# A change to a kernel

A Trainium2 kernel in raw Bass. Each change is traced through the code before it is run; then its result is given, and at the end why.

## The inputs

From the reference program:

~~~python
D_MODEL = 1024
BATCH = 1
SEQ = 512
DEPTH = 2
N_MIXERS = 2
ROPE_THETA = 500000.0
RMS_EPS = 1e-6
Q_BLOCK = 128
MLA_HEADS = 16
MLA_NOPE = 128
MLA_ROPE = 64
MLA_V = 128
MLA_QK = MLA_NOPE + MLA_ROPE
MLA_Q_LORA = 384
MLA_KV_LORA = 256
MLA_IN = MLA_Q_LORA + MLA_KV_LORA + MLA_ROPE + MLA_HEADS * MLA_V
NSA_HEADS = 16
NSA_GROUPS = 4
NSA_HPG = NSA_HEADS // NSA_GROUPS
NSA_DK = 96
NSA_DV = 64
NSA_ROT = NSA_DK // 4
CMP_LEN = 32
CMP_STRIDE = 16
SEL_LEN = 64
N_SELECT = 16
WINDOW = 512
NSA_Q_BLOCK = 64
SEL_FORCE = 1e4
NSA_SIZES = (NSA_HEADS * NSA_DK,
             NSA_GROUPS * NSA_DK, NSA_GROUPS * NSA_DV,
             NSA_GROUPS * NSA_DK, NSA_GROUPS * NSA_DV,
             NSA_GROUPS * NSA_DK, NSA_GROUPS * NSA_DV,
             3 * NSA_HEADS, NSA_HEADS * NSA_DV)
NSA_IN = sum(NSA_SIZES)
kernel_name = "hybrid_mla_nsa_gated_trunk"
_drawn_inputs = setup_inputs
def setup_inputs(seed: int = 0) -> dict:
    key = jax.random.key(seed)
    k = jax.random.split(key, 24)
    n_mla = (DEPTH + N_MIXERS - 1) // N_MIXERS
    n_nsa = (DEPTH + N_MIXERS - 2) // N_MIXERS
    def dense(kk, shape):
        return jax.random.normal(kk, shape, jnp.float32) * shape[-2] ** -0.5
    def gain(kk, shape):
        return 1.0 + 0.05 * jax.random.normal(kk, shape, jnp.float32)
    x = jax.random.normal(k[0], (BATCH, SEQ, D_MODEL), jnp.float32)
    offsets = jax.random.randint(k[1], (BATCH, 1), 0, 1024, dtype=jnp.int32)
    positions = offsets + jnp.arange(SEQ, dtype=jnp.int32)[None, :]
    return {
        "x": x,
        "positions": positions,
        "norm_g": gain(k[2], (DEPTH, D_MODEL)),
        "mla_w_in": dense(k[3], (n_mla, D_MODEL, MLA_IN)),
        "mla_g_cq": gain(k[4], (n_mla, MLA_Q_LORA)),
        "mla_w_uq": dense(k[5], (n_mla, MLA_Q_LORA, MLA_HEADS * MLA_QK)),
        "mla_g_ckv": gain(k[6], (n_mla, MLA_KV_LORA)),
        "mla_w_ukv": dense(k[7], (n_mla, MLA_KV_LORA, MLA_HEADS * (MLA_NOPE + MLA_V))),
        "mla_g_q": gain(k[8], (n_mla, MLA_QK)),
        "mla_g_k": gain(k[9], (n_mla, MLA_QK)),
        "mla_w_out": dense(k[10], (n_mla, MLA_HEADS * MLA_V, D_MODEL)),
        "nsa_w_in": dense(k[11], (n_nsa, D_MODEL, NSA_IN)),
        "nsa_g_q": gain(k[12], (n_nsa, NSA_DK)),
        "nsa_g_k": gain(k[13], (n_nsa, 3, NSA_DK)),
        "nsa_pe_k": 0.02 * jax.random.normal(k[14], (n_nsa, CMP_LEN, NSA_DK), jnp.float32),
        "nsa_w1_k": dense(k[15], (n_nsa, CMP_LEN * NSA_DK, NSA_DK)),
        "nsa_w2_k": dense(k[16], (n_nsa, NSA_DK, NSA_DK)),
        "nsa_pe_v": 0.02 * jax.random.normal(k[17], (n_nsa, CMP_LEN, NSA_DV), jnp.float32),
        "nsa_w1_v": dense(k[18], (n_nsa, CMP_LEN * NSA_DV, NSA_DV)),
        "nsa_w2_v": dense(k[19], (n_nsa, NSA_DV, NSA_DV)),
        "nsa_w_out": dense(k[20], (n_nsa, NSA_HEADS * NSA_DV, D_MODEL)),
    }
def setup_inputs(seed=0):
    import zlib
    import numpy as np
    out = dict(_drawn_inputs(seed))
    spreads = {}
    factors = {'norm_g': 3.798,
     'mla_g_cq': 8.0,
     'mla_g_ckv': 7.961,
     'mla_g_q': 8.0,
     'mla_g_k': 8.0,
     'nsa_g_q': 8.0,
     'nsa_g_k': 8.0,
     'nsa_pe_k': 8.0,
     'nsa_pe_v': 64.0}
    for name, (base, spread) in spreads.items():
        noise = np.random.default_rng([zlib.crc32(name.encode()), seed]).standard_normal(out[name].shape)
        drawn = base * np.exp(spread * noise) if base else spread * noise
        out[name] = __import__('jax').numpy.asarray(drawn.astype(out[name].dtype))
    for name, factor in factors.items():
        out[name] = (out[name] * factor).astype(out[name].dtype)
    return out
~~~

## The kernel

This version passes the check below. Parts that the changes do not touch are left out, as marked.

~~~python
from contextlib import ExitStack
import numpy as np
import concourse.bass as bass
from concourse import mybir
F32 = mybir.dt.float32
F32R = mybir.dt.float32r
BF16 = mybir.dt.bfloat16
I32 = mybir.dt.int32
ACT = mybir.ActivationFunctionType
ALU = mybir.AluOpType
AX = mybir.AxisListType
P = 128
SEQ, DM = 512, 1024
NT = SEQ // P
# ... lines 15 to 17 left out
FLOOR = -1e20
H = 16
NOPE, ROPE, DV0 = 128, 64, 128
QK = NOPE + ROPE
HQK = QK // 2
# ... lines 23 to 27 left out
WQ, WKV = QK, NOPE + DV0
G, HPG, DK, DV = 4, 4, 96, 64
# ... lines 30 to 32 left out
NCMP = (SEQ - LCMP) // STRIDE + 1
NC = 32
QW = H * DK
# ... lines 36 to 39 left out
FREQS = HALF0 + HALF1
# ... lines 41 to 49 left out
        self.eng, self.sem, self.n, self.base = eng, sem, 0, 0
    def link(self, ins):
        ins.then_inc(self.sem, 1)
        self.n += 1
        self.eng.wait_ge(self.sem, self.base + self.n)
    def enter(self, i, steps):
        self.start, self.steps = self.base + self.n, steps
        self.base, self.n = self.start + i * steps, 0
    def leave(self, trips):
        assert self.n == self.steps, (self.n, self.steps)
        self.base, self.n = self.start + trips * self.steps, 0
def mm3(nc, out, a, b, start, stop):
    nc.tensor.matmul(out, a[0], b[0], start=start, stop=False)
    nc.tensor.matmul(out, a[0], b[1], start=False, stop=False)
    return nc.tensor.matmul(out, a[1], b[0], start=False, stop=stop)
def trunk(nc, x, positions, inv_freq, norm_g, mla_w_in, mla_g_cq, mla_w_uq, mla_g_ckv, mla_w_ukv,
          mla_g_q, mla_g_k, mla_w_out, nsa_w_in, nsa_g_q, nsa_g_k, nsa_pe_k, nsa_w1_k, nsa_w2_k,
          nsa_pe_v, nsa_w1_v, nsa_w2_v, nsa_w_out, out):
    with ExitStack() as whole:
        names = set()
        def sem(name):
            assert name not in names
            names.add(name)
            return whole.enter_context(nc.semaphore(name))
        def sb(ctx, name, shape, dt=F32):
            return ctx.enter_context(nc.sbuf_tensor(name, shape, dt))
        keep = lambda name, shape, dt=F32: sb(whole, name, shape, dt)
        whole.enter_context(nc.allow_non_contiguous_dma(reason="gains and positions are short"))
        bank = [whole.enter_context(nc.psum_tensor(f"bank{b}", [P, 512], F32)) for b in range(8)]
        x_sb = keep("x_sb", [P, NT, DM])
        ident = keep("ident", [P, P])
        identb = keep("identb", [P, P], BF16)
        causal = keep("causal", [P, P], BF16)
        cmask = keep("cmask", [P, NT, NC])
# ... lines 84 to 263 left out
        def transpose_block(ctx, tag, src, kt, gain, dst_hi, dst_lo, norm=None, before=None):
# ... lines 265 to 338 left out
        with ExitStack() as layer:
# ... lines 340 to 392 left out
            with ExitStack() as ctx:
# ... lines 394 to 404 left out
                prob = sb(ctx, "prob", [P, 2, SEQ])
                probT = sb(ctx, "probT", [P, 2, SEQ])
                negmax = sb(ctx, "negmax", [P, 2, NT])
# ... lines 408 to 415 left out
                x_done, x_hi = sem("x_done"), sem("x_hi")
                s_done, max_done, exp_done = sem("s_done"), sem("max_done"), sem("exp_done")
                t_done, pt_ready, pv_done, o_free = sem("t_done"), sem("pt_ready"), sem("pv_done"), sem("o_free")
# ... lines 419 to 422 left out
                def positive(v):
# ... lines 424 to 438 left out
                def heads(eng, step):
                    with eng.Fori(0, H - 4, 2) as h:
                        step(h, 0, True, True)
                        step(h + 1, 1, True, True)
                    for h in range(H - 4, H):
                        step(h, h % 2, h + 1 < H, h + 2 < H)
                @block.tensor
                def _(pe):
                    def project(n, a, t):
# ... lines 448 to 451 left out
                        tok = slice(t * P, (t + 1) * P)
# ... lines 453 to 455 left out
                        for k in range(KKV):
                            last = mm3(nc, p_bank[t % 2][:, WQ:WQ + WKV],
# ... lines 458 to 460 left out
                    def turn(n, t):
# ... lines 462 to 465 left out
                        for part in range(4):
                            src = (qn, kn)[part // 2][:, t, (part % 2) * HQK:(part % 2 + 1) * HQK]
                            last = nc.tensor.transpose(x_bank[t % 2][0:HQK, part * P:(part + 1) * P], src, ident[:, :])
                        last.then_inc(x_done, 1)
                    def scores(h, a, i):
                        if i == 0:
                            pe.wait_ge(x_free, 4 * h + 4)
                        tok, keys = slice(i * P, (i + 1) * P), (i + 1) * P
                        dst = score_bank[i % 2]
                        for part in range(2):
                            mm3(nc, dst[:, 0:keys], (qkT_hi[a][:, part, tok], qkT_lo[a][:, part, tok]),
                                (qkT_hi[a][:, 2 + part, 0:keys], qkT_lo[a][:, 2 + part, 0:keys]),
                                start=part == 0, stop=False)
                        nc.tensor.matmul(dst[:, tok], identb[:, :], causal[:, :], start=False,
                                         stop=True).then_inc(s_done, 1)
                    def turn_probs(h, i):
                        pe.wait_ge(exp_done, 4 * h + i + 1)
                        if i == NT - 1:
                            pe.wait_ge(pt_ready, 4 * h + i)
                        for j in range(i + 1):
                            last = nc.tensor.transpose(pt_bank[:, j * P:(j + 1) * P],
                                                       prob[:, i % 2, j * P:(j + 1) * P], ident[:, :])
                        last.then_inc(t_done, 1)
                    def values(h, i):
                        pe.wait_ge(pt_ready, 4 * h + i + 1)
                        pe.wait_ge(o_free, 4 * h + i + 1)
                        for j in range(i + 1):
                            last = nc.tensor.matmul(o_bank[:, 0:DV0], probT[:, i % 2, j * P:(j + 1) * P],
                                                    v_all[:, j, bass.ds(h * DV0, DV0)],
                                                    start=j == 0, stop=j == i)
                        last.then_inc(pv_done, 1)
                    def step(h, a, x, p):
                        for i in range(NT):
                            scores(h, a, i)
                            if x:
                                turn(h + 1, i)
                            if i >= 2:
                                values(h, i - 2)
                            if i >= 1:
                                turn_probs(h, i - 1)
                            if p:
                                project(h + 2, a, i)
                        turn_probs(h, 3)
                        values(h, 2)
                        values(h, 3)
# ... lines 511 to 517 left out
                def _(act):
# ... lines 519 to 523 left out
                    def stats(n, t):
# ... lines 525 to 528 left out
                        nc.scalar.activation(sq_junk[:, 0:QK], src[:, 0:QK], ACT.Square, scale=float(QK) ** -0.5,
                                             accum_out=ms[:, t, 0:1])
# ... lines 531 to 534 left out
                    def high(n, a, t):
                        act.wait_ge(x_done, 4 * n + t + 1)
                        nc.scalar.activation(qkT_hi[a][:, :, t * P:(t + 1) * P],
                                             x_bank[t % 2][0:HQK, :].rearrange("p (a t) -> p a t", a=4),
                                             ACT.Copy).then_inc(x_hi, 1)
                    def exponential(h, a, i):
                        act.wait_ge(max_done, 4 * h + i + 1)
                        keys = (i + 1) * P
                        nc.scalar.activation(prob[:, i % 2, 0:keys], score_bank[i % 2][:, 0:keys], ACT.Exp,
                                             bias=negmax[:, a, i:i + 1], accum_out=rowsum[:, a, i:i + 1]
                                             ).then_inc(exp_done, 1)
# ... lines 546 to 549 left out
                    def step(h, a, x, p):
                        for i in range(NT):
                            exponential(h, a, i)
                            if x:
                                high(h + 1, 1 - a, i)
                            if i == 0 and (not isinstance(h, int) or h + 3 < H):
                                split_weights(h + 3, 1 - a)
                            if i >= 2:
                                probs_out(h, i - 1)
                            if p:
                                stats(h + 2, i)
# ... lines 561 to 600 left out
                def _(dve):
# ... lines 602 to 615 left out
                    def low(n, a, t):
                        dve.wait_ge(x_hi, 4 * n + t + 1)
                        at = slice(t * P, (t + 1) * P)
                        nc.vector.tensor_tensor(qkT_lo[a][:, :, at],
                                                x_bank[t % 2][0:HQK, :].rearrange("p (a t) -> p a t", a=4),
                                                qkT_hi[a][:, :, at].bitcast(F32), ALU.subtract).then_inc(x_free, 1)
                    def maximum(h, a, i):
                        dve.wait_ge(s_done, 4 * h + i + 1)
                        nc.vector.tensor_reduce(negmax[:, a, i:i + 1], score_bank[i % 2][:, 0:(i + 1) * P], AX.X,
                                                ALU.max, negate=True).then_inc(max_done, 1)
                    def probs_out(h, i):
                        dve.wait_ge(t_done, 4 * h + i + 1)
                        nc.vector.tensor_copy(probT[:, i % 2, 0:(i + 1) * P],
                                              pt_bank[:, 0:(i + 1) * P]).then_inc(pt_ready, 1)
                    def gate(h, a, i):
                        o.link(nc.vector.reciprocal(rinv[:, i:i + 1], rowsum[:, a, i:i + 1]))
                        dve.wait_ge(pv_done, 4 * h + i + 1)
                        at = z_sb[:, i, bass.ds(h * DV0, DV0)]
                        nc.vector.scalar_tensor_tensor(at, o_bank[:, 0:DV0], rinv[:, i:i + 1], at, ALU.mult,
                                                       ALU.mult).then_inc(o_free, 1)
                    def step(h, a, x, p):
                        for i in range(NT):
                            maximum(h, a, i)
                            if x:
                                low(h + 1, 1 - a, i)
                            if i == 0 and (not isinstance(h, int) or h + 3 < H):
                                split_weights(h + 3, 1 - a)
                            if i == 1:
                                probs_out(h, 0)
                            if i >= 2:
                                gate(h, a, i - 2)
                            if p and i >= 1:
                                scale(h + 2, i - 1)
                        probs_out(h, 3)
                        gate(h, a, 2)
                        if p:
                            scale(h + 2, 3)
                        gate(h, a, 3)
# ... lines 654 to 663 left out
                    with dve.Fori(0, H - 4, 2) as h:
                        o.base, o.n = h * NT, 0
                        step(h, 0, True, True)
                        step(h + 1, 1, True, True)
                    o.base, o.n = (H - 4) * NT, 0
                    for h in range(H - 4, H):
                        step(h, h % 2, h + 1 < H, h + 2 < H)
            with ExitStack() as ph:
                o_hi = sb(ph, "o_hi", [P, ZZ // P, SEQ], F32R)
                o_lo = sb(ph, "o_lo", [P, ZZ // P, SEQ], F32R)
                with ExitStack() as ctx:
                    transpose_block(ctx, "o0", z_sb, ZZ // P, None, o_hi, o_lo)
                with ExitStack() as ctx:
                    def evacuate(what, t, c0, width, acc):
                        at = x_sb[:, t, bass.ds(c0, width)]
                        return nc.vector.tensor_tensor(at, acc, at, ALU.add)
                    run_stream(ctx, [(mla_w_out[0], 0, CW, DM // CW, "x")], o_hi, o_lo, evacuate, "dve")
# ... lines 681 to 687 stand in the diff
                h_hi = sb(ph, "h1_hi", [P, DM // P, SEQ], F32R)
                h_lo = sb(ph, "h1_lo", [P, DM // P, SEQ], F32R)
                with ExitStack() as ctx:
                    transpose_block(ctx, "x1", x_sb, DM // P, g_x[:, 1, :], h_hi, h_lo, norm=[(0, DM)])
                with ExitStack() as ctx:
                    def evacuate(what, t, c0, width, acc):
                        dst = {"q": qs, "kv": kv, "g": gates, "z": z_sb}[what]
                        return nc.vector.tensor_copy(dst[:, t, bass.ds(c0, width)], acc)
                    w = nsa_w_in[0]
                    run_stream(ctx, [(w, 0, CW, QW // CW, "q"), (w, QW, G * DK, KVW // (G * DK), "kv"),
                                     (w, QW + KVW, GW, 1, "g"), (w, QW + KVW + GW, CW, Z1 // CW, "z")],
                               h_hi, h_lo, evacuate, "dve")
            kT_hi = sb(mixer, "kT_hi", [DK, 2, G, SEQ], F32R)
            kT_lo = sb(mixer, "kT_lo", [DK, 2, G, SEQ], F32R)
            kcT_hi = sb(mixer, "kcT_hi", [DK, G, NC], F32R)
            kcT_lo = sb(mixer, "kcT_lo", [DK, G, NC], F32R)
            v_diag = sb(mixer, "v_diag", [P, G, NT, DV])
            with ExitStack() as ctx:
# ... lines 706 to 718 left out
                loaded1, dve_s, mean_ready, factor1 = sem("loaded1"), sem("dve_o1"), sem("mean_ready1"), sem("factor1")
                normed_b, turned1, copied1 = sem("normed1"), sem("turned1"), sem("copied1")
                hi1, silu1, gate1, pool_s, spread = sem("hi1"), sem("silu1"), sem("gate1"), sem("pool_o1"), sem("spread1")
# ... lines 722 to 729 left out
                def norm_rotate(dve, o, view, heads, gain, t, rows, number):
# ... lines 731 to 733 left out
                    nc.vector.tensor_reduce(mean[0:rows, 0:heads], s, AX.X, ALU.add).then_inc(mean_ready, 1)
# ... lines 735 to 761 left out
                def _(pe):
                    for g in range(G):
                        for t in range(NT):
                            last = nc.tensor.transpose(bank[g][0:DK, t * P:(t + 1) * P],
                                                       kv[:, t, KC + g * DK:KC + (g + 1) * DK], ident[:, :])
                        last.then_inc(turned1, 1)
                    for g in range(G):
                        for t in range(NT):
                            last = nc.tensor.transpose(bank[4 + g][0:DV, t * P:(t + 1) * P],
# ... lines 771 to 775 left out
                    nc.tensor.transpose(bank[0][0:DV, LCMP:2 * LCMP], pev[:, :],
                                        ident[0:LCMP, 0:LCMP]).then_inc(turned1, 1)
                    pe.wait_ge(copied1, 9)
                    for w1, srcT, peT, bb, bh, d in ((w1k, kcT, pekT, 1, 2, DK), (w1v, vcT, pevT, 3, 4, DV)):
# ... lines 780 to 782 left out
                        for l in range(LCMP):
                            rhs = srcT[:, :, l:l + (NCMP - 1) * STRIDE + 1:STRIDE]
                            last = nc.tensor.matmul(bank[bh][0:d, 0:G * NCMP].rearrange("p (g n) -> p g n", g=G),
                                                    w1[:, l, :], rhs, start=l == 0, stop=l == LCMP - 1)
                        last.then_inc(turned1, 1)
                    pe.wait_ge(silu1, 2)
                    for g in range(G):
                        last = nc.tensor.matmul(bank[5][0:NC, g * DK:(g + 1) * DK], hidk[:, g, :], w2k[:, :],
                                                start=True, stop=True)
                    last.then_inc(turned1, 1)
                    for g in range(G):
                        last = nc.tensor.matmul(bank[6][0:NC, g * DV:(g + 1) * DV], hidv[:, g, :], w2v[:, :],
                                                start=True, stop=True)
                    last.then_inc(turned1, 1)
                    pe.wait_ge(normed_b, 1)
                    for g in range(G):
                        last = nc.tensor.transpose(bank[7][0:DK, g * NC:(g + 1) * NC], kcmp[:, g, :],
                                                   ident[0:NC, 0:NC])
                    last.then_inc(turned1, 1)
                    pe.wait_ge(normed_b, 1 + len(work))
                    for b, c0 in enumerate((KS, KW)):
                        for g in range(G):
# ... lines 805 to 808 left out
                            for t in range(NT):
                                last = nc.tensor.transpose(bank[u % 4][0:DK, t * P:(t + 1) * P],
                                                           kv[:, t, c0 + g * DK:c0 + (g + 1) * DK], ident[:, :])
                            last.then_inc(turned1, 1)
                @block.scalar
                def _(act):
                    nc.scalar.activation(gates[:, :, :], gates[:, :, :], ACT.Sigmoid)
# ... lines 816 to 818 left out
                    act.wait_ge(copied1, 11)
                    nc.scalar.activation(hidk[:, :, 0:NCMP], bank[2][0:DK, 0:G * NCMP].rearrange("p (g n) -> p g n", g=G),
                                         ACT.Silu, bias=biask[:, 0:1]).then_inc(silu1, 1)
                    nc.scalar.activation(hidv[:, :, 0:NCMP], bank[4][0:DV, 0:G * NCMP].rearrange("p (g n) -> p g n", g=G),
                                         ACT.Silu, bias=biasv[:, 0:1]).then_inc(silu1, 1)
                    act.wait_ge(turned1, 14)
                    nc.scalar.activation(kcT_hi[:, :, :], bank[7][0:DK, 0:G * NC].rearrange("p (g n) -> p g n", g=G),
                                         ACT.Copy).then_inc(hi1, 1)
                    for u in range(2 * G):
                        act.wait_ge(turned1, 15 + u)
                        nc.scalar.activation(kT_hi[:, u // G, u % G, :], bank[u % 4][0:DK, :],
                                             ACT.Copy).then_inc(hi1, 1)
                @block.gpsimd
                def _(pool):
# ... lines 833 to 840 stand in the diff
                        o.link(nc.gpsimd.tensor_scalar(m, m, 1.0 / DK, EPS, ALU.mult, ALU.add))
                        nc.gpsimd.tensor_tensor(m, m, minus_half[0:rows, 0:heads], ALU.pow).then_inc(factor1, 1)
                @block.vector
                def _(dve):
                    o = Order(dve, dve_s)
                    for g in range(G):
                        dve.wait_ge(turned1, g + 1)
                        nc.vector.tensor_copy(kcT[:, g, :], bank[g][0:DK, :]).then_inc(copied1, 1)
                    for g in range(G):
                        dve.wait_ge(turned1, G + g + 1)
                        nc.vector.tensor_copy(vcT[:, g, :], bank[4 + g][0:DV, :]).then_inc(copied1, 1)
                    dve.wait_ge(turned1, 9)
                    nc.vector.tensor_copy(pekT[:, :], bank[0][0:DK, 0:LCMP])
                    nc.vector.tensor_copy(pevT[:, :], bank[0][0:DV, LCMP:2 * LCMP]).then_inc(copied1, 1)
                    dve.wait_ge(turned1, 11)
                    dve.wait_ge(spread, 1)
                    nc.vector.tensor_copy(biask[:, :], bank[1][0:DK, 0:1]).then_inc(copied1, 1)
                    nc.vector.tensor_copy(biasv[:, :], bank[3][0:DV, 0:1]).then_inc(copied1, 1)
                    dve.wait_ge(turned1, 13)
                    nc.vector.tensor_copy(vcmp[:, :, :], bank[6][0:NC, 0:G * DV].rearrange("p (g d) -> p g d", g=G)
                                          ).then_inc(spread, 1)
                    o.link(nc.vector.tensor_copy(kcmp[:, :, :],
                                                 bank[5][0:NC, 0:G * DK].rearrange("p (g d) -> p g d", g=G)))
                    norm_rotate(dve, o, kcmp[:, :, :], G, gk1[:, 0, :], NT, NC, 1)
                    dve.wait_ge(hi1, 1)
                    nc.vector.tensor_tensor(kcT_lo[:, :, :], bank[7][0:DK, 0:G * NC].rearrange("p (g n) -> p g n", g=G),
                                            kcT_hi[:, :, :].bitcast(F32), ALU.subtract).then_inc(copied1, 1)
                    for number, (view, heads, gain, t) in enumerate(work):
                        norm_rotate(dve, o, view(), heads, gain, t, P, number + 2)
                    for u in range(2 * G):
                        dve.wait_ge(hi1, 2 + u)
                        nc.vector.tensor_tensor(kT_lo[:, u // G, u % G, :], bank[u % 4][0:DK, :],
                                                kT_hi[:, u // G, u % G, :].bitcast(F32),
                                                ALU.subtract).then_inc(copied1, 1)
# ... lines 875 to 886 stand in the diff
                c_eT = sb(ctx, "c_eT", [P, P])
                c_max = sb(ctx, "c_max", [P, NT])
                c_sum = sb(ctx, "c_sum", [P, NT])
# ... lines 890 to 1071 stand in the diff
                o_lo = sb(ph, "o1_lo", [P, Z1 // P, SEQ], F32R)
                with ExitStack() as ctx:
                    transpose_block(ctx, "o1", z_sb, Z1 // P, None, o_hi, o_lo)
                with ExitStack() as ctx:
                    def evacuate(what, t, c0, width, acc):
                        at = x_sb[:, t, bass.ds(c0, width)]
                        return nc.vector.tensor_tensor(at, acc, at, ALU.add)
                    run_stream(ctx, [(nsa_w_out[0], 0, CW, DM // CW, "x")], o_hi, o_lo, evacuate, "dve")
                with ExitStack() as ctx:
                    stored = sem("stored")
                    block = ctx.enter_context(nc.Block())
                    @block.sync
                    def _(sp):
                        for t in range(NT):
                            sp.dma_start(out[0, t * P:(t + 1) * P, :], x_sb[:, t, :]).then_inc(stored, 16)
# ... lines 1087 to 1105 left out
~~~

## The check

Each version is built for the chip and then run in the instruction-level simulator with its race detector on. The run must end, and the outputs must be finite and agree with the reference within bounds. A version can fail by a data race, a semaphore race, a deadlock, NaN or inf, wrong values, a read of memory that it has not written, or a refusal by the build. The simulator fills memory that was never written with NaN and refuses most reads of bytes that still belong to an earlier tile.

## Change 1, to the kernel above

~~~diff
--- before.py
+++ after.py
@@ -681,7 +681,7 @@
         with ExitStack() as layer:
             z_sb = sb(layer, "z1_sb", [P, NT, Z1])
             mixer = ExitStack()
-            qs = sb(mixer, "qs", [P, NT, QW + DK])
+            qs = sb(mixer, "qs", [P, NT, QW])
             kv = sb(mixer, "kv", [P, NT, KVW])
             gates = sb(mixer, "gates", [P, NT, GW])
             with ExitStack() as ph:
@@ -833,8 +833,7 @@
                     o = Order(pool, pool_s)
                     nc.gpsimd.memset(hidk[:, :, :], 0.0)
                     nc.gpsimd.memset(hidv[:, :, :], 0.0)
-                    nc.gpsimd.memset(v_diag[:, :, :, :], 0.0)
-                    nc.gpsimd.memset(qs[:, :, QW:QW + DK], 0.0).then_inc(spread, 1)
+                    nc.gpsimd.memset(v_diag[:, :, :, :], 0.0).then_inc(spread, 1)
                     for number, (rows, heads) in enumerate([(NC, G)] + [(P, w[1]) for w in work]):
                         pool.wait_ge(mean_ready, number + 1)
                         m = mean[0:rows, 0:heads]
@@ -875,12 +874,12 @@
             with ExitStack() as ctx:
                 U = 2 * NT
                 q_stage = sb(ctx, "q_stage", [P, NT, DK])
-                qT_hi = sb(ctx, "qT_hi", [DK, SEQ], F32R)
-                qT_lo = sb(ctx, "qT_lo", [DK, SEQ], F32R)
+                qT_hi = [sb(ctx, f"qT_hi{a}", [DK, SEQ], F32R) for a in range(2)]
+                qT_lo = [sb(ctx, f"qT_lo{a}", [DK, SEQ], F32R) for a in range(2)]
                 prob = sb(ctx, "prob1", [P, 3, SEQ])
                 probT = sb(ctx, "probT1", [P, 2, SEQ])
-                negmax = sb(ctx, "negmax1", [P, U])
-                sums = sb(ctx, "sums1", [P, U])
+                negmax = sb(ctx, "negmax1", [P, 2, U])
+                sums = sb(ctx, "sums1", [P, 2, U])
                 coef = sb(ctx, "coef1", [P, U])
                 c_s = sb(ctx, "c_s", [P, NT, NC])
                 c_e = sb(ctx, "c_e", [P, NT, NC])
@@ -890,182 +889,233 @@
                 c_coef = sb(ctx, "c_coef", [P, NT])
                 o_sw = sb(ctx, "o_sw", [P, NT, 2, DV])
                 o_c = sb(ctx, "o_c", [P, NT, DV])
-                score_bank, pt_bank, o_bank, c_bank, x_bank = bank[0:3], bank[3:5], bank[5], bank[6], bank[7]
-                x_done, x_hi, q_ready = sem("x_done1"), sem("x_hi1"), sem("q_ready1")
+                score_bank, pt_bank, o_bank, c_bank = bank[0:3], bank[3:5], bank[5:7], bank[7]
+                x_done, x_hi, q_ready, q_staged = sem("x_done1"), sem("x_hi1"), sem("q_ready1"), sem("q_staged")
                 s_done, max_done, exp_done = sem("s_done1"), sem("max_done1"), sem("exp_done1")
                 t_done, pt_ready, pv_done = sem("t_done1"), sem("pt_ready1"), sem("pv_done1")
-                pt_ready_act = sem("pt_ready_act1")
-                c_done, c_shift, c_exp, ct_done, ct_ready, cv_done = (sem(n) for n in (
-                    "c_done", "c_shift", "c_exp", "ct_done", "ct_ready", "cv_done"))
+                pt_ready_act, coef_done = sem("pt_ready_act1"), sem("coef_done")
+                c_done, c_left, c_shift, c_exp, ct_done, ct_ready, cv_done, cv_left = (sem(n) for n in (
+                    "c_done", "c_left", "c_shift", "c_exp", "ct_done", "ct_ready", "cv_done", "cv_left"))
                 o_left, mixed, dve_s, pool_s = sem("o_left"), sem("mixed"), sem("dve_o2"), sem("pool_o2")
-                coef_done, q_staged = sem("coef_done"), sem("q_staged")
                 block = ctx.enter_context(nc.Block())
-                positive = lambda v: not isinstance(v, int) or v > 0
-                by_act = (1, 2, 5, 6)
+                by_act = (1, 3, 5, 6, 7)
                 n_act, n_dve = len(by_act), U - len(by_act)
+                keys_of = lambda u: (u // 2 + 1) * P
+                def heads(eng, step):
+                    step(0, 0, False, True)
+                    step(1, 1, True, True)
+                    with eng.Fori(1, H // 2 - 1) as pair:
+                        step(2 * pair, 0, True, True)
+                        step(2 * pair + 1, 1, True, True)
+                    step(H - 2, 0, True, True)
+                    step(H - 1, 1, True, False)
                 @block.tensor
                 def _(pe):
                     def turn_q(n):
                         pe.wait_ge(q_staged, n + 1)
                         for t in range(NT):
-                            last = nc.tensor.transpose(x_bank[0:DK, t * P:(t + 1) * P],
+                            last = nc.tensor.transpose(c_bank[0:DK, t * P:(t + 1) * P],
                                                        q_stage[:, t, :], ident[:, :])
                         last.then_inc(x_done, 1)
-                    def scores(h, g, u):
+                    def scores(h, a, u):
                         i, b = u // 2, u % 2
                         tok, keys = slice(i * P, (i + 1) * P), (i + 1) * P
                         dst = score_bank[u % 3]
-                        mm3(nc, dst[:, 0:keys], (qT_hi[:, tok], qT_lo[:, tok]),
-                            (kT_hi[:, b, g, 0:keys], kT_lo[:, b, g, 0:keys]), start=True, stop=False)
+                        mm3(nc, dst[:, 0:keys], (qT_hi[a][:, tok], qT_lo[a][:, tok]),
+                            (kT_hi[:, b, h // HPG, 0:keys], kT_lo[:, b, h // HPG, 0:keys]), start=True, stop=False)
                         nc.tensor.matmul(dst[:, tok], identb[:, :], causal[:, :], start=False,
                                          stop=True).then_inc(s_done, 1)
+                    def compressed_scores(h, a):
+                        for i in range(NT):
+                            tok = slice(i * P, (i + 1) * P)
+                            last = mm3(nc, c_bank[:, i * NC:(i + 1) * NC], (qT_hi[a][:, tok], qT_lo[a][:, tok]),
+                                       (kcT_hi[:, h // HPG, :], kcT_lo[:, h // HPG, :]), start=True, stop=True)
+                        last.then_inc(c_done, 1)
                     def turn_probs(h, u):
                         pe.wait_ge(exp_done, U * h + u + 1)
-                        i = u // 2
-                        for j in range(i + 1):
+                        for j in range(u // 2 + 1):
                             last = nc.tensor.transpose(pt_bank[u % 2][:, j * P:(j + 1) * P],
                                                        prob[:, u % 3, j * P:(j + 1) * P], ident[:, :])
                         last.then_inc(t_done, 1)
-                    def values(h, g, u):
+                    def values(h, a, u):
                         i, b = u // 2, u % 2
                         if u in by_act:
                             pe.wait_ge(pt_ready_act, n_act * h + by_act.index(u) + 1)
                         else:
-                            pe.wait_ge(pt_ready, n_dve * h + u + 1 - sum(a < u for a in by_act))
-                        if u == 0:
-                            pe.wait_ge(o_left, h + 1)
+                            pe.wait_ge(pt_ready, n_dve * h + u + 1 - sum(v < u for v in by_act))
+                        if u == 0 and (not isinstance(h, int) or h >= 2):
+                            pe.wait_ge(o_left, h - 1)
                         for j in range(i + 1):
                             c0 = (VS, VW)[b]
-                            last = nc.tensor.matmul(o_bank[:, u * DV:(u + 1) * DV], probT[:, u % 2, j * P:(j + 1) * P],
-                                                    kv[:, j, bass.ds(c0 + g * DV, DV)], start=j == 0, stop=j == i)
+                            last = nc.tensor.matmul(o_bank[a][:, u * DV:(u + 1) * DV],
+                                                    probT[:, u % 2, j * P:(j + 1) * P],
+                                                    kv[:, j, bass.ds(c0 + (h // HPG) * DV, DV)],
+                                                    start=j == 0, stop=j == i)
                         last.then_inc(pv_done, 1)
+                    def step(h, a, prev, nxt):
+                        for k in range(U):
+                            if k < U - 2:
+                                scores(h, a, k + 2)
+                            turn_probs(h, k)
+                            if k == 1 and nxt:
+                                pe.wait_ge(c_left, h + 1)
+                                turn_q(h + 1)
+                            if k == 3:
+                                if nxt:
+                                    pe.wait_ge(q_ready, h + 2)
+                                pe.wait_ge(c_exp, h + 1)
+                                nc.tensor.transpose(c_bank[:, 0:P], c_e[:, :, :].rearrange("p i n -> p (i n)"),
+                                                    ident[:, :]).then_inc(ct_done, 1)
+                            if k == 5:
+                                pe.wait_ge(ct_ready, h + 1)
+                                nc.tensor.matmul(c_bank[:, 0:NT * DV], c_eT[:, :],
+                                                 v_diag[:, h // HPG, :, :].rearrange("p i d -> p (i d)"),
+                                                 start=True, stop=True).then_inc(cv_done, 1)
+                            if k:
+                                values(h, a, k - 1)
+                            elif prev:
+                                values(h - 1, 1 - a, U - 1)
+                            if k == U - 1 and nxt:
+                                pe.wait_ge(cv_left, h + 1)
+                                compressed_scores(h + 1, 1 - a)
+                            if k >= U - 2 and nxt:
+                                scores(h + 1, 1 - a, k + 2 - U)
                     turn_q(0)
-                    with pe.Fori(0, G) as g:
-                        with pe.Fori(0, HPG) as hh:
-                            h = g * HPG + hh
-                            pe.wait_ge(q_ready, h + 1)
-                            pe.wait_ge(o_left, h + 1)
-                            for i in range(NT):
-                                tok = slice(i * P, (i + 1) * P)
-                                last = mm3(nc, c_bank[:, i * NC:(i + 1) * NC], (qT_hi[:, tok], qT_lo[:, tok]),
-                                           (kcT_hi[:, g, :], kcT_lo[:, g, :]), start=True, stop=True)
-                            last.then_inc(c_done, 1)
-                            for u in range(U + 3):
-                                if u < U:
-                                    scores(h, g, u)
-                                if u == U:
-                                    turn_q(h + 1)
-                                if 2 <= u < U + 2:
-                                    turn_probs(h, u - 2)
-                                if u >= 3:
-                                    values(h, g, u - 3)
-                                if u == 4:
-                                    pe.wait_ge(c_exp, h + 1)
-                                    nc.tensor.transpose(c_bank[:, 0:P], c_e[:, :, :].rearrange("p i n -> p (i n)"),
-                                                        ident[:, :]).then_inc(ct_done, 1)
-                                if u == 6:
-                                    pe.wait_ge(ct_ready, h + 1)
-                                    nc.tensor.matmul(c_bank[:, 0:NT * DV], c_eT[:, :],
-                                                     v_diag[:, g, :, :].rearrange("p i d -> p (i d)"),
-                                                     start=True, stop=True).then_inc(cv_done, 1)
+                    pe.wait_ge(q_ready, 1)
+                    compressed_scores(0, 0)
+                    scores(0, 0, 0)
+                    scores(0, 0, 1)
+                    heads(pe, step)
+                    values(H - 1, 1, U - 1)
                 @block.scalar
                 def _(act):
-                    def high(n):
+                    def high(n, a):
                         act.wait_ge(x_done, n + 1)
-                        nc.scalar.activation(qT_hi[:, :], x_bank[0:DK, :], ACT.Copy).then_inc(x_hi, 1)
-                    high(0)
-                    with act.Fori(0, H) as h:
-                        for u in range(U + 2):
-                            if u < U:
-                                act.wait_ge(max_done, U * h + u + 1)
-                                keys = (u // 2 + 1) * P
-                                nc.scalar.activation(prob[:, u % 3, 0:keys], score_bank[u % 3][:, 0:keys], ACT.Exp,
-                                                     bias=negmax[:, u:u + 1], accum_out=sums[:, u:u + 1]
-                                                     ).then_inc(exp_done, 1)
-                            if u == 1:
+                        nc.scalar.activation(qT_hi[a][:, :], c_bank[0:DK, :], ACT.Copy).then_inc(x_hi, 1)
+                    def exponential(h, a, u):
+                        act.wait_ge(max_done, U * h + u + 1)
+                        nc.scalar.activation(prob[:, u % 3, 0:keys_of(u)], score_bank[u % 3][:, 0:keys_of(u)],
+                                             ACT.Exp, bias=negmax[:, a, u:u + 1], accum_out=sums[:, a, u:u + 1]
+                                             ).then_inc(exp_done, 1)
+                    def step(h, a, prev, nxt):
+                        for k in range(U):
+                            if k < U - 2:
+                                exponential(h, a, k + 2)
+                            if k in by_act:
+                                act.wait_ge(t_done, U * h + k + 1)
+                                nc.scalar.activation(probT[:, k % 2, 0:keys_of(k)], pt_bank[k % 2][:, 0:keys_of(k)],
+                                                     ACT.Copy).then_inc(pt_ready_act, 1)
+                            if k == 1:
+                                if nxt:
+                                    high(h + 1, 1 - a)
                                 act.wait_ge(c_shift, h + 1)
                                 nc.scalar.activation(c_e[:, :, :], c_s[:, :, :], ACT.Exp).then_inc(c_exp, 1)
-                            if u - 2 in by_act:
-                                if u - 2 == by_act[-1]:
-                                    high(h + 1)
-                                act.wait_ge(t_done, U * h + u - 2 + 1)
-                                keys = ((u - 2) // 2 + 1) * P
-                                nc.scalar.activation(probT[:, (u - 2) % 2, 0:keys], pt_bank[(u - 2) % 2][:, 0:keys],
-                                                     ACT.Copy).then_inc(pt_ready_act, 1)
+                            if k >= U - 2 and nxt:
+                                exponential(h + 1, 1 - a, k + 2 - U)
+                    high(0, 0)
+                    exponential(0, 0, 0)
+                    exponential(0, 0, 1)
+                    heads(act, step)
                 @block.gpsimd
                 def _(pool):
                     o = Order(pool, pool_s)
                     def stage(n):
                         nc.gpsimd.tensor_copy(q_stage[:, :, :], qs[:, :, bass.ds(n * DK, DK)]).then_inc(q_staged, 1)
-                    stage(0)
-                    nc.gpsimd.memset(o_c[:, :, :], 0.0).then_inc(mixed, 1)
-                    with pool.Fori(0, H) as h:
-                        o.enter(h, 2)
-                        pool.wait_ge(x_done, h + 1)
-                        stage(h + 1)
-                        pool.wait_ge(o_left, h + 2)
+                    def mix(h):
+                        pool.wait_ge(o_left, h + 1)
                         o.link(nc.gpsimd.tensor_tensor(o_c[:, :, :], o_c[:, :, :], o_sw[:, :, 0, :], ALU.add))
                         o.link(nc.gpsimd.tensor_tensor(o_c[:, :, :], o_c[:, :, :], o_sw[:, :, 1, :], ALU.add))
                         at = z_sb[:, :, bass.ds(h * DV, DV)]
                         nc.gpsimd.tensor_tensor(at, o_c[:, :, :], at, ALU.mult).then_inc(mixed, 1)
-                        o.leave(H)
+                    def step(h, a, prev, nxt):
+                        if not isinstance(h, int) or h + 2 < H:
+                            pool.wait_ge(x_done, h + 2)
+                            stage(h + 2)
+                        if prev:
+                            o.base, o.n = 2 * (h - 1), 0
+                            mix(h - 1)
+                    stage(0)
+                    pool.wait_ge(x_done, 1)
+                    stage(1)
+                    heads(pool, step)
+                    mix(H - 1)
                 @block.vector
                 def _(dve):
                     o = Order(dve, dve_s)
-                    def low(n):
+                    def low(n, a):
                         dve.wait_ge(x_hi, n + 1)
-                        nc.vector.tensor_tensor(qT_lo[:, :], x_bank[0:DK, :], qT_hi[:, :].bitcast(F32),
+                        nc.vector.tensor_tensor(qT_lo[a][:, :], c_bank[0:DK, :], qT_hi[a][:, :].bitcast(F32),
                                                 ALU.subtract).then_inc(q_ready, 1)
-                    nc.vector.memset(coef[:, :], 0.0).then_inc(o_left, 1)
-                    dve.wait_ge(o_left, 1)
-                    low(0)
-                    with dve.Fori(0, H) as h:
-                        o.enter(h, 7)
-                        gate = gates[:, :, bass.ds(h * 3, 3)]
-                        dve.wait_ge(c_done, h + 1)
-                        o.link(nc.vector.tensor_tensor(c_s[:, :, :], c_bank[:, 0:NT * NC].rearrange("p (i n) -> p i n", n=NC),
-                                                       cmask[:, :, :], ALU.add))
-                        o.link(nc.vector.tensor_reduce(c_max[:, :], c_s[:, :, :], AX.X, ALU.max))
-                        o.link(nc.vector.tensor_scalar(c_max[:, :], c_max[:, :], FLOOR, None, ALU.max))
-                        nc.vector.tensor_tensor(c_s[:, :, :], c_s[:, :, :],
-                                                c_max[:, :].unsqueeze(2).to_broadcast([P, NT, NC]),
-                                                ALU.subtract).then_inc(c_shift, 1)
-                        for u in range(U + 2):
-                            if u < U:
-                                dve.wait_ge(s_done, U * h + u + 1)
-                                nc.vector.tensor_reduce(negmax[:, u:u + 1], score_bank[u % 3][:, 0:(u // 2 + 1) * P],
-                                                        AX.X, ALU.max, negate=True).then_inc(max_done, 1)
-                            if u == 3:
+                    def maximum(h, a, u):
+                        dve.wait_ge(s_done, U * h + u + 1)
+                        nc.vector.tensor_reduce(negmax[:, a, u:u + 1], score_bank[u % 3][:, 0:keys_of(u)],
+                                                AX.X, ALU.max, negate=True).then_inc(max_done, 1)
+                    def leave(h, a):
+                        dve.wait_ge(exp_done, U * h + U)
+                        o.link(nc.vector.reciprocal(coef[:, :], sums[:, a, :]))
+                        two = coef[:, :].rearrange("p (i b) -> p i b", b=2)
+                        nc.vector.tensor_tensor(two, two, gates[:, :, bass.ds(h * 3 + 1, 2)],
+                                                ALU.mult).then_inc(coef_done, 1)
+                        dve.wait_ge(coef_done, h + 1)
+                        dve.wait_ge(pv_done, U * h + U)
+                        nc.vector.tensor_tensor(o_sw[:, :, :, :].rearrange("p i b d -> p (i b) d"),
+                                                o_bank[a][:, :].rearrange("p (u d) -> p u d", d=DV),
+                                                coef[:, :].unsqueeze(2).to_broadcast([P, U, DV]),
+                                                ALU.mult).then_inc(o_left, 1)
+                    def step(h, a, prev, nxt):
+                        o.base, o.n = 7 * h, 0
+                        for k in range(U):
+                            if k < U - 2:
+                                maximum(h, a, k + 2)
+                            if k == 0:
+                                dve.wait_ge(c_done, h + 1)
+                                nc.vector.tensor_tensor(c_s[:, :, :],
+                                                        c_bank[:, 0:NT * NC].rearrange("p (i n) -> p i n", n=NC),
+                                                        cmask[:, :, :], ALU.add).then_inc(c_left, 1)
+                                dve.wait_ge(c_left, h + 1)
+                                o.link(nc.vector.tensor_reduce(c_max[:, :], c_s[:, :, :], AX.X, ALU.max))
+                                o.link(nc.vector.tensor_scalar(c_max[:, :], c_max[:, :], FLOOR, None, ALU.max))
+                                nc.vector.tensor_tensor(c_s[:, :, :], c_s[:, :, :],
+                                                        c_max[:, :].unsqueeze(2).to_broadcast([P, NT, NC]),
+                                                        ALU.subtract).then_inc(c_shift, 1)
+                            if k not in by_act:
+                                dve.wait_ge(t_done, U * h + k + 1)
+                                nc.vector.tensor_copy(probT[:, k % 2, 0:keys_of(k)],
+                                                      pt_bank[k % 2][:, 0:keys_of(k)]).then_inc(pt_ready, 1)
+                            if k == 1 and prev:
+                                leave(h - 1, 1 - a)
+                            elif k == 1:
+                                o.link(nc.vector.memset(coef[:, :], 0.0))
+                            if k == 2:
+                                if nxt:
+                                    low(h + 1, 1 - a)
                                 dve.wait_ge(c_exp, h + 1)
                                 o.link(nc.vector.tensor_reduce(c_sum[:, :], c_e[:, :, :], AX.X, ALU.add))
                                 o.link(nc.vector.tensor_scalar(c_sum[:, :], c_sum[:, :], 1e-30, None, ALU.max))
                                 o.link(nc.vector.reciprocal(c_coef[:, :], c_sum[:, :]))
-                                nc.vector.tensor_tensor(c_coef[:, :], c_coef[:, :], gate[:, :, 0], ALU.mult)
-                            if u == 5:
+                                o.link(nc.vector.tensor_tensor(c_coef[:, :], c_coef[:, :],
+                                                               gates[:, :, bass.ds(h * 3, 1)].rearrange("p t g -> p (t g)"),
+                                                               ALU.mult))
+                            if k == 4:
                                 dve.wait_ge(ct_done, h + 1)
                                 nc.vector.tensor_copy(c_eT[:, :], c_bank[:, 0:P]).then_inc(ct_ready, 1)
-                            if 0 <= u - 2 and u - 2 not in by_act:
-                                if u - 2 == U - 1:
-                                    low(h + 1)
-                                dve.wait_ge(t_done, U * h + u - 2 + 1)
-                                keys = ((u - 2) // 2 + 1) * P
-                                nc.vector.tensor_copy(probT[:, (u - 2) % 2, 0:keys],
-                                                      pt_bank[(u - 2) % 2][:, 0:keys]).then_inc(pt_ready, 1)
-                        o.link(nc.vector.reciprocal(coef[:, :], sums[:, :]))
-                        nc.vector.tensor_tensor(coef[:, :].rearrange("p (i b) -> p i b", b=2),
-                                                coef[:, :].rearrange("p (i b) -> p i b", b=2), gate[:, :, 1:3], ALU.mult
-                                                ).then_inc(coef_done, 1)
-                        dve.wait_ge(coef_done, h + 1)
-                        dve.wait_ge(cv_done, h + 1)
-                        dve.wait_ge(mixed, h + 1)
-                        nc.vector.tensor_tensor(o_c[:, :, :], c_bank[:, 0:NT * DV].rearrange("p (i d) -> p i d", d=DV),
-                                                c_coef[:, :].unsqueeze(2).to_broadcast([P, NT, DV]), ALU.mult)
-                        dve.wait_ge(pv_done, U * h + U)
-                        nc.vector.tensor_tensor(o_sw[:, :, :, :].rearrange("p i b d -> p (i b) d"),
-                                                o_bank[:, :].rearrange("p (u d) -> p u d", d=DV),
-                                                coef[:, :].unsqueeze(2).to_broadcast([P, U, DV]),
-                                                ALU.mult).then_inc(o_left, 1)
-                        o.leave(H)
+                            if k == 6:
+                                if prev:
+                                    dve.wait_ge(mixed, h)
+                                dve.wait_ge(cv_done, h + 1)
+                                nc.vector.tensor_tensor(o_c[:, :, :],
+                                                        c_bank[:, 0:NT * DV].rearrange("p (i d) -> p i d", d=DV),
+                                                        c_coef[:, :].unsqueeze(2).to_broadcast([P, NT, DV]),
+                                                        ALU.mult).then_inc(cv_left, 1)
+                            if k >= U - 2 and nxt:
+                                maximum(h + 1, 1 - a, k + 2 - U)
+                        assert o.n == 7, o.n
+                    low(0, 0)
+                    maximum(0, 0, 0)
+                    maximum(0, 0, 1)
+                    heads(dve, step)
+                    o.base, o.n = 7 * H, 0
+                    leave(H - 1, 1)
             mixer.close()
             with ExitStack() as ph:
                 o_hi = sb(ph, "o1_hi", [P, Z1 // P, SEQ], F32R)
~~~

### Trace

1. Hunks in order.
 - `qs` loses its `DK` pad columns.
 - The pool memset of that pad goes; `.then_inc(spread, 1)` moves to the `v_diag` memset.
 - `qT_hi`/`qT_lo` become two buffers each; `negmax` and `sums` get a parity index.
 - `x_bank` disappears. `o_bank` is banks 5 and 6, and `c_bank` (bank 7) also takes the q transposes.
 - New semaphores are `c_left` and `cv_left`; `by_act` is (1,3,5,6,7).
 - PE, ACT, Pool and DVE move to `heads`/`step(h, a, prev, nxt)`, with scores two units ahead across heads.

2. `heads` trips: steps 0 and 1, then `Fori(1, 7)` gives pairs 1..6, heads 2..13, then 14 and 15. That is sixteen heads with parity h%2. `prev` is false only for 0 and `nxt` only for 15.

3. Pad removal: does anything stage head 16? Pool stages 0 and 1 first, then `stage(h + 2)`. Heads 0 and 1 stage 2 and 3, the loop stages 4..15, and heads 14 and 15 fail `h + 2 < H`. The last column is 16*96 = QW. `spread` still receives one pool increment and one from the `vcmp` copy. The `hidk` and `hidv` memsets stand before it as before.

4. q_stage: `stage(h+2)` waits `x_done >= h+2`, the count of `turn_q(h+1)`, the reader of the old contents. `turn_q(h+1)` waits `q_staged >= h+2`, met by stage(h+1). Counts agree at h=0 (2, 2) and h=14 (16, 16).

5. Bank 7 now has four uses per head. For h=2:
 - compressed_scores(2) gives `c_done` 3; DVE adds the mask, `c_left` 3.
 - PE at k=1 waits `c_left` 3 before turn_q(3), `x_done` 4; ACT high waits it, `x_hi` 4; DVE low waits that, `q_ready` 4.
 - PE at k=3 waits `q_ready` 4 and `c_exp` 3 before the transpose, `ct_done` 3; DVE copies at k=4, `ct_ready` 3.
 - PE at k=5 waits it, `cv_done` 3; DVE reads at k=6, `cv_left` 3; PE at k=7 waits `cv_left` 3 before compressed_scores(3).
 Each two-engine handoff is guarded by bank. In head 15 the `q_ready` wait is absent, but no high or low exists there, and `c_exp` 16 implies `c_shift` 16, which follows the `c_left` wait. In the prologue `q_ready` 1 guards compressed_scores(0).

6. Accumulation bits in bank 7: the four `mm3` groups run one after another, each start=True. A later start clears bits of finished columns only, and the Trainium skill's PSUM page says the data stays. The same holds for the u groups of `o_bank[a]`.

7. Score banks u%3: at k, scores(h,k+2) reuses the bank of u=k-1, and turn_probs(h,k-1) waited for its exponential. Across heads, scores(h+1,0) takes bank 0, last u=6; turn_probs(h,6) just waited `exp_done` 8h+7. scores(h+1,1) takes bank 1, last u=7, after the wait for 8h+8. scores(h,2) uses bank 2, last u=5. The maximum precedes each exponential by `max_done`. PE, DVE and ACT all number units 2..7 then 0, 1 of the next head.

8. prob slots: exp(h+1,0) overwrites slot 0, read by turn_probs(h,6). Its `max_done` follows `s_done` of scores(h+1,0), issued later on PE. Matmuls complete in program order by the TensorE page. Slot 1 with u=7 is the same.

9. pt_bank and probT. turn_probs(h,k) rewrites the bank of k-2; values(h,k-2), issued at step k-1, waited for its copy. For k=0 it is values(h-1,6) at k=7; for k=1 values(h-1,7) at k=0. probT copy k waits `t_done` 8h+k+1, which is behind values(k-2). Counts: ACT makes 5 copies with indices 0..4; DVE copies 0,2,4 give 1, 3-1=2, 5-2=3. The final `values(H-1, 1, U-1)` waits 5*15+5=80, the total.

10. o_bank parity: values(h,a,0) waits `o_left >= h-1`, the increment of leave(h-2), the last reader of that bank. For h=2 it is 1; h=0 and 1 meet fresh banks. While leave(h-1) reads bank 1-a, PE writes bank a. values(h+1, 1-a, 0) waits `o_left` h, given by leave(h-1).

11. qT parity: high(h+1) overwrites the buffer of h-1. Its last reader is scores(h-1,7), at k=5 of the step before, earlier on PE than turn_q(h+1). scores(h+1,0) at k=6 follows the `q_ready` wait at k=3.

12. sums and negmax: exp(h+1,0) writes sums[1-a] after maximum(h+1,0), which DVE issues at k=6. leave(h-1)'s reciprocal of that half was completed by `o.link` at k=1. leave(h-1) waits `exp_done` 8h, so all eight sums exist and the old negmax readers are done.

13. Same-engine hazards on DVE. The skill warns that a read after write needs a wait. The `c_s` add is followed by a `c_left` wait; reduce, max and reciprocal are linked; the `coef` product waits `coef_done`; `c_coef` is linked. Links: 2 at k=0, 1 at k=1 (memset in head 0, reciprocal otherwise), 4 at k=2, making 7. The last leave uses base 112. The rewrite of `coef` follows `mixed >= h`, which implies the former `o_left`. The rewrite of `c_coef` follows `c_done`, behind `cv_left`.

14. o_c and o_sw: DVE writes o_c at k=6 after `mixed >= h`, that is mix(h-1) finished. leave(h) writes o_sw in step h+1, after that same wait. mix(h) waits `o_left` h+1. Is o_c of head h finished then? For h<15 `cv_left` to PE to `c_done` closes it. For h=15 the o_c write only precedes the `o_left` instruction on DVE's strict FIFO, with two waited instructions in between (reciprocal link and `coef_done`). Dropping the o_c memset is safe: head 0 writes o_c first. Pool Order bases are 2(h-1); the tail continues from 28+2 to 31 and 32.

15. c_e and c_eT: ACT rewrites c_e after `c_shift` h+1, which DVE gives after its linked reduce and after waiting `ct_done` h. c_eT is rewritten after `cv_done` h was waited. c_s is rewritten after `c_exp` h.

16. Deadlock walk, middle head. PE k=1 needs `c_left` (DVE k=0) and staged q (pool step h-1, before mix(h-2)). DVE k=1 needs values(h-1,7), PE k=0. ACT k=1 needs turn_q and `c_shift`. DVE k=2 needs `x_hi` and `c_exp`, both ACT k=1, whose needs are DVE k<=1 and PE k=1. PE k=3 needs DVE k=2; PE k=5 needs DVE k=4. DVE k=6 needs PE k=5 and mix(h-1), fed by `o_left` at k=1 and `x_done` at PE k=1. PE k=7 needs DVE k=6, whose maximum(h+1,0) needs only PE k=6. No cycle appears.

17. Build questions. `h // HPG` is applied to a loop expression as an index; `gates[:, :, bass.ds(h * 3, 1)].rearrange("p t g -> p (t g)")` merges a strided dim with one of size 1, giving [P, 4]. Whether the builder accepts them is not settled by printed lines; the addresses are right, for instance heads 4..7 use group 1. Pool touches no PSUM. Space in this phase grows by 4 KiB of qT and 64 bytes, less 1.5 KiB of qs, with the printed buffers far from the limit.

18. Weighing: no race, cycle or wrong index was found. The riskiest new access is turn_q writing bank 7 between the compressed stages; `pe.wait_ge(c_left, h + 1)` and the `q_ready` wait at k=3 close it. The remaining doubt is the builder's treatment of step 17's expressions. The forecast is a pass.

Verdict before the run: it passes the check (chance of passing: 84 in 100).

### Result

The version passed the check.

## Why change 1 passed

A near version failed with a data race:

~~~text
RaceCondition: Single-core race (core 0)
READ(sums1) without proper synchronization with prior op WRITE(sums1) which is Activation instruction #725, but this READ is only synchronized with Activation instructions through #724.
Prior Instruction I-6335 : ACT Activation wait:S[max_done1]>=127 out=[dt.float32@prob1_set:[[1536, 128], [1, 512]], dt.float32@sums1_set+14:[[16, 128], [1, 1]]] in=[dt.float32@bank0_set:[[512, 128], [1, 512]], dt.float32@negmax1_set+14:[[16, 128], [1, 1]], 1, 0] func=ActivationFunctionType.Exp  update:S[exp_done1]++1
[cut]
~~~

From that version to this one:

~~~diff
--- before.py
+++ after.py
@@ -1052,4 +1052,5 @@
                                                 AX.X, ALU.max, negate=True).then_inc(max_done, 1)
                     def leave(h, a):
+                        dve.wait_ge(exp_done, U * h + U)
                         o.link(nc.vector.reciprocal(coef[:, :], sums[:, a, :]))
                         two = coef[:, :].rearrange("p (i b) -> p i b", b=2)
~~~

The weak place is the tail call `leave(H - 1, 1)`. Its reciprocal reads all eight columns of `sums[:, 1, :]`.

In earlier heads `leave(h - 1, 1 - a)` runs at k=1, after the k=0 copy has waited `t_done` 8h+1. PE issued that transpose behind `exp_done` 8h+1, so all the old sums are already complete.

After head 15 no such wait remains. With `by_act = (1, 3, 5, 6, 7)`, DVE copies only units 0, 2 and 4. Its last relevant wait is `cv_done` 16 at k=6. PE signals that at k=5, after `turn_probs(15, 5)` has waited `exp_done` 126. Units 6 and 7 stay uncovered.

`dve.wait_ge(exp_done, U * h + U)` asks for 128 and closes both. The near version lacks only this line. Its message names the ACT Exp waiting `max_done1` 127 = 8*15+7, output `sums1_set+14` (half 1, unit 6) and `bank0_set` (6 mod 3). The cut message does not print the reading instruction, but the only printed read of `sums` is the reciprocal in `leave`, and half 1 with unit 6 of head 15 makes it the tail call.

The rule comes from the message: a read needs a wait that covers its producer on the other engine. `pv_done` 128 would cover it, but is waited only after the reciprocal.

The trace in hindsight. The forecast was right. Step 12 decided it with "leave(h-1) waits `exp_done` 8h, so all eight sums exist"; it did not single out the tail, where the value is 128 and the wait is indispensable. Step 4's "Counts agree at h=0 (2, 2) and h=14 (16, 16)" holds for the `q_staged` wait and its count. It does not extend to the pool's `x_done` wait: at h=14 `h + 2 < H` fails, so no such wait exists there; the last in `step` is 15 at h=13. Step 17's "far from the limit" was a guess, since the total is not printed. The pass settles that space suffices and that the builder accepts `h // HPG` and the `rearrange`. It also shows the checker accepts step 14's unlinked `o_c` write for head 15; for the chip it settles nothing.

To carry over. When a software pipeline moves work into the next iteration and moves copies to another engine, recount for the tail call which producer counts its engine has really waited for, since the next iteration's waits are absent there.
